# A change to a kernel

A Trainium2 kernel in raw Bass. Each change is traced through the code before it is run; then its result is given, and at the end why.

## The inputs

From the reference program:

~~~python
D_MODEL = 1024
BATCH = 1
SEQ = 256
DEPTH = 1
CONV_CH = 512
CONV_WIDTH = 31
N_HEADS = 8
HEAD_DIM = 64
ATTN_W = N_HEADS * HEAD_DIM
MOBA_BLOCK = 256
MOBA_TOPK = 3
Q_CHUNK = 128
N_EXPERTS = 32
TOP_K = 4
D_FF = D_MODEL
SWIGLU_LIMIT = 7.0
SWIGLU_ALPHA = 1.702
MOE_ROWS = 256
N_IN = 2 * CONV_CH + 3 * ATTN_W + 2 * D_MODEL
EPS = 1e-6
kernel_name = "hybrid_conformer_moba_moe_block"
_drawn_inputs = setup_inputs
def setup_inputs(seed: int = 0) -> dict:
    key = jax.random.key(seed)
    ks = jax.random.split(key, 20)
    L, D, C, A, E, F = DEPTH, D_MODEL, CONV_CH, ATTN_W, N_EXPERTS, D_FF
    n = jax.random.normal
    f32 = jnp.float32
    return {
        "x": n(ks[0], (BATCH, SEQ, D), f32),
        "norm1_g": 1.0 + 0.01 * n(ks[1], (L, D), f32),
        "w_in": n(ks[2], (L, D, N_IN), f32) * D ** -0.5,
        "b_gates": 0.01 * n(ks[3], (L, 2 * D), f32),
        "conv_dw": n(ks[4], (L, CONV_WIDTH, C), f32) * CONV_WIDTH ** -0.5,
        "conv_dw_b": 0.01 * n(ks[5], (L, C), f32),
        "conv_ln_g": 1.0 + 0.01 * n(ks[6], (L, C), f32),
        "conv_ln_b": 0.01 * n(ks[7], (L, C), f32),
        "w_conv_out": n(ks[8], (L, C, D), f32) * C ** -0.5,
        "q_norm_g": 1.0 + 0.01 * n(ks[9], (L, HEAD_DIM), f32),
        "k_norm_g": 1.0 + 0.01 * n(ks[10], (L, HEAD_DIM), f32),
        "w_attn_out": n(ks[11], (L, A, D), f32) * A ** -0.5,
        "w_out": n(ks[12], (L, D, D), f32) * D ** -0.5,
        "norm2_g": 1.0 + 0.01 * n(ks[13], (L, D), f32),
        "w_router": n(ks[14], (L, D, E), f32) * D ** -0.5,
        "b_router": 0.01 * n(ks[15], (L, E), f32),
        "w_up_gate": n(ks[16], (L, E, D, 2 * F), f32) * D ** -0.5,
        "b_up_gate": 0.01 * n(ks[17], (L, E, 2 * F), f32),
        "w_down": n(ks[18], (L, E, F, D), f32) * F ** -0.5,
        "b_down": 0.01 * n(ks[19], (L, E, D), f32),
    }
def setup_inputs(seed=0):
    import zlib
    import numpy as np
    out = dict(_drawn_inputs(seed))
    spreads = {}
    factors = {'norm1_g': 2.987,
     'b_gates': 8.0,
     'conv_dw_b': 8.72,
     'conv_ln_g': 68.217,
     'conv_ln_b': 76.35,
     'q_norm_g': 22.674,
     'k_norm_g': 8.0,
     'b_router': 10.332,
     'b_up_gate': 25.768,
     'b_down': 95.153,
     'norm2_g': 12.052}
    for name, (base, spread) in spreads.items():
        noise = np.random.default_rng([zlib.crc32(name.encode()), seed]).standard_normal(out[name].shape)
        drawn = base * np.exp(spread * noise) if base else spread * noise
        out[name] = __import__('jax').numpy.asarray(drawn.astype(out[name].dtype))
    for name, factor in factors.items():
        out[name] = (out[name] * factor).astype(out[name].dtype)
    return out
~~~

## The kernel

This version passes the check below. Parts that the changes do not touch are left out, as marked.

~~~python
import concourse.bass as bass
from concourse import mybir
from contextlib import ExitStack
F32 = mybir.dt.float32
F32R = mybir.dt.float32r
I32 = mybir.dt.int32
U32 = mybir.dt.uint32
ALU = mybir.AluOpType
ACT = mybir.ActivationFunctionType
AX = mybir.AxisListType
P = 128
T = 256
MT = T // P
D = 1024
KD = D // P
# ... lines 16 to 20 left out
E = 32
TOPK = 4
# ... lines 23 to 26 left out
SLOTS = 32
REP = P // SLOTS
WIDE = 64
MAX_TILES = T // SLOTS
ITEMS = TOPK * T // SLOTS + E
T_FIRST, T_EXPERT, T_TILE, T_ORDER = 0, E + 1, E + 1 + ITEMS, E + 1 + 2 * ITEMS
TABLE = T_ORDER + E
WIDE_FIRST, WIDE_EVERY = 7, 4
GROUPS = 9
UPS = 4
UPK = KD // UPS
FAR = 1e30
def hybrid_block(nc, x, norm1_g, w_in, b_gates, conv_dw, conv_dw_b, conv_ln_g, conv_ln_b, w_conv_out,
# ... lines 40 to 42 left out
    with ctx:
        def sb(name, shape, dt=F32):
            return ctx.enter_context(nc.sbuf_tensor(name, shape, dt))
        def sem(name):
            return ctx.enter_context(nc.semaphore(name))
        def sb_placed(name, columns):
            t = sb(name, [P, columns])
            return t, nc.sbuf_base - 4 * columns
        UP_EVEN, EVEN_AT = sb_placed("up_even", KD * 2 * FF)
        UP_ODD, ODD_AT = sb_placed("up_odd", KD * 2 * FF)
        DOWN_EVEN, DOWN_AT = sb_placed("down_even", KD * D)
# ... lines 54 to 62 stand in the diff
        def part(name, at, column, n):
            return nc.alloc_sbuf_tensor_at(name, [P, n], F32R, offset=at + 4 * column)
        w_lo = [part("w_lo0", E_AT, 0, 4096), part("w_lo1", DOWN_AT, 0, 4096), part("w_lo2", DOWN_AT, 4096, 4096)]
        w_hi = [part("w_hi0", EVEN_AT, 0, 4096), part("w_hi1", EVEN_AT, 4096, 4096)]
        u_r = [part(n, EVEN_AT, 8192 + 2048 * i, 2048)[:, :].rearrange("p (k t) -> p k t", k=KD)
               for i, n in enumerate(("u_hi", "u_lo"))]
        ao_r = [part(n, ODD_AT, 10240 + 1024 * i, 1024)[:, :].rearrange("p (k t) -> p k t", k=KC)
# ... lines 70 to 82 left out
        std_c = tmp(9344, 256)
        rstd_c = tmp(9600, 256)
        dist = tmp(9856, 384)
        qn = tmp(10240, 1024, a=MT)
        kn = tmp(11264, 1024, a=MT)
        vv = tmp(12288, 1024, a=MT)
        qT = tmp(13312, 1024, a=KC)
# ... lines 90 to 102 stand in the diff
        junk2 = REG_R[:, 0:1024]
        eq = REG_R[:, 512:768].rearrange("p (m j e) -> p m j e", m=MT, j=TOPK)
        eqg = REG_R[:, 768:1024].rearrange("p (m j e) -> p m j e", m=MT, j=TOPK)
        trow = REG_R[0:1, 1088:1088 + ITEMS]
        past = REG_R[0:E, 1024:1024 + ITEMS]
        ACT_A, ACT_B, ACT_C = [REG_M[:, 256 * i:256 * i + 256] for i in range(3)]
        YR = REG_M[:, 768:1280]
        actT = REG_R[:, 896:1152].rearrange("p (j s) -> p j s", j=2)
        XT = REG_R[:, 0:KD * SLOTS].rearrange("p (j c) -> p j c", j=2)
        XS = REG_R[:, KD * SLOTS:2 * KD * SLOTS]
        hot = REG_R[:, 512:512 + MT * SLOTS].rearrange("p (m s) -> p m s", m=MT)
        hotg = REG_R[:, 640:896].rearrange("p (m s) -> p m s", m=MT)
        outs = UP_EVEN[:, 0:2048].rearrange("p (m d) -> p m d", m=MT)
        bdown = UP_EVEN[0:E, 2048:2048 + D]
        gT = sb("gates_t", [E, T])
        wr = REG_M[:, 0:KD * E].rearrange("p (k e) -> p k e", k=KD)
        ident = sb("ident", [P, P])
        tri = REG_M[:, 768:768 + P]
        ones = REG_M[:, 896:896 + P]
        iota = sb("iota", [P, T])
        par = sb("par", [P, 38])
        g2c = sb("g2c", [P, KD])
        dwT = REG_M[:, 256:256 + KC * TAPS].rearrange("p (c w) -> p c w", c=KC)
        epst = sb("epst", [P, 1])
        st = sb("st", [P, 24])
        ssqk = sb("ssqk", [P, 2 * MT * HEADS])
        rqk = sb("rqk", [P, 2 * MT * HEADS])
        mx = sb("mx", [P, 2, 2])
# ... lines 131 to 138 left out
        gt4 = REG_M[:, 444:444 + MT * TOPK].rearrange("p (m j) -> p m j", m=MT)
        gate = sb("gate", [P, MT, E])
        msk = REG_M[:, 452:452 + MT * E].rearrange("p (m e) -> p m e", m=MT)
        pos = sb("pos", [P, MT, E])
        steps_over = REG_M[0:E, 548:548 + MAX_TILES]
# ... lines 144 to 146 left out
        before = REG_M[0:E, 562:562 + E]
# ... lines 148 to 151 left out
        cum = sb("cum", [1, TABLE], I32)
        pick = sb("pick", [P, E])
        quarter_of = sb("quarter_of", [P, P])
        gcur = sb("gcur", [P, MT])
        gslot = sb("gslot", [P, 1])
        bup = sb("bup", [P, 512])
        sel = sb("sel", [P, P])
# ... lines 159 to 163 left out
        bank = [ctx.enter_context(nc.psum_tensor(f"bank{i}", [P, 512], F32)) for i in range(8)]
        UP, ACT_T, GA, YB = bank[0:4]
        def up_columns(a, k, q):
            return up[a][:, k, :].rearrange("p (g f) -> p g f", g=2)[:, :, 256 * q:256 * q + 256]
# ... lines 168 to 170 left out
        def sems(names):
            return [sem(n) for n in names.split()]
        par_in, small_in, bup_in, bdown_in, out_sem = sems("par_in small_in bup_in bdown_in out_sem")
# ... lines 174 to 176 left out
        up_in = [[sem(f"up_in{a}_{c}") for c in range(UPS)] for a in range(2)]
        down_in = [[sem(f"down_in{a}_{c}") for c in range(4)] for a in range(2)]
        pool_const, expert_const = sems("pool_const expert_const")
        act_step, dve_step, pool_step = sems("act_step dve_step pool_step")
        bank_full = [sem(f"bank_full{i}") for i in range(4)]
        bank_free = [sem(f"bank_free{i}") for i in range(4)]
        ssx, rstd_ready, rstd_row, par_full, par_ready = sems("ssx rstd_ready rstd_row par_full par_ready")
        w_hi_ready, w_lo_ready, u_hi_ready, u_lo_ready = sems("w_hi_ready w_lo_ready u_hi_ready u_lo_ready")
        mix_hi, mix_lo, cv_hi, cv_lo, o_hi = sems("mix_hi mix_lo cv_hi cv_lo o_hi")
        q_copied, qk_std, rqk_ready, qk_scaled, qkT_full, qkT_ready = sems("q_copied qk_std rqk_ready qk_scaled qkT_full qkT_ready")
        s_full, s_read, nmx_ready, exp_done, rsm_ready = sems("s_full s_read nmx_ready exp_done rsm_ready")
# ... lines 188 to 195 stand in the diff
        down_done = [sem(f"down_done{c}") for c in range(4)]
        clip_ready, lin_ready, sigm_ready, act_ready, actT_full, actT_ready = sems(
            "clip_ready lin_ready sigm_ready act_ready actT_full actT_ready")
        y_high, y_ready, moe_step = sems("y_high y_ready moe_step")
        out_left, out_right = sems("out_left out_right")
        block = ctx.enter_context(nc.Block())
        win = w_in.rearrange("(k p) n -> p k n", p=P)
        stream = [(win[:, :, 512 * i:512 * i + 512], slots[i % 3].rearrange("p (k n) -> p k n", k=KD))
                  for i in range(GROUPS)]
        ATT_W, CONV_W, OUT_W = GROUPS, GROUPS + 1, GROUPS + 2
# ... lines 206 to 210 left out
        for half in range(2):
# ... lines 212 to 227 left out
        U_ATT = U_G + 2 * GROUPS + 2
        U_CONV = U_ATT + 4
        U_OUT = U_CONV + 4
        U_U2T = U_OUT + 4
        U_LOG = U_U2T + 4
        U_TAB = U_LOG + 1
        U_WIDE = U_TAB + 2
# ... lines 235 to 242 stand in the diff
        def full(eng, u):
            eng.wait_ge(bank_full[u % 4], u // 4 + 1)
        def freed(eng, u):
            eng.wait_ge(bank_free[u % 4], u // 4 + 1)
        def used(eng, i):
            full(eng, LAST_USE[i])
        @block.sync
        def _(sp):
            for m in range(MT):
                sp.dma_start(hx[:, m, :], x[m * P:(m + 1) * P, :]).then_inc(x_in[m], 16)
            sp.dma_start(dwr, conv_dw).then_inc(par_in, 16)
            sp.dma_start(rows[8:24, :], b_gates.rearrange("(r c) -> r c", c=P)).then_inc(par_in, 16)
            for r, src in ((36, q_norm_g), (37, k_norm_g)):
                sp.dma_start(rows[r:r + 1, :].rearrange("r (h d) -> r h d", h=2),
                             src.rearrange("(r h d) -> r h d", r=1, h=1).to_broadcast([1, 2, HD])).then_inc(par_in, 16)
# ... lines 258 to 262 left out
            def load_up(a, c, e):
                n = UPK * 2 * FF
                sp.dma_start(up_part(a, c), w_up_gate[e, :, :].rearrange("(p k) n -> p (k n)", k=KD)[:, n * c:n * c + n]
                             ).then_inc(up_in[a][c], 16)
            def load_down(a, c, e):
                sp.dma_start(down_part(a, c), w_down[e, 2 * c * P:(2 * c + 2) * P, :].rearrange("(p r) n -> p (r n)", r=2)
                             ).then_inc(down_in[a][c], 16)
            for i, (src, dst) in enumerate(stream):
                if i >= 3:
                    used(sp, i - 3)
                if i == 0:
                    for c in range(4):
                        sp.dma_start(dst[:, 2 * c:2 * c + 2, :], src[:, 2 * c:2 * c + 2, :]).then_inc(g0_in[c], 16)
                else:
# ... lines 277 to 282 stand in the diff
                if i == CONV_W:
                    sp.wait_ge(pv_done, HEADS)
                    load_up(1, 3, 1)
            sp.wait_ge(cv_lo, 1)
            load_up(1, 2, 1)
            used(sp, CONV_W)
# ... lines 289 to 291 left out
            sp.wait_ge(mix_ready, 4)
# ... lines 293 to 295 left out
            used(sp, OUT_W + 1)
            load_up(0, 0, 0)
            load_up(0, 2, 0)
            load_down(0, 2, 0)
            load_down(0, 3, 0)
            load_down(1, 2, 1)
# ... lines 302 to 310 stand in the diff
            def items_before(t):
                return sp.value_load(cum[0:1, bass.ds(t + T_FIRST, 1)], min_val=1, max_val=ITEMS - 1)
            def fetch_up(a, e, items):
                n = UPK * 2 * FF
                for c in range(UPS):
                    sp.wait_ge(up_done[c], items)
                    sp.dma_start(up_part(a, c), w_up_gate[bass.ds(e, 1), :, :].rearrange("e (p k) n -> p (e k n)", k=KD)[:, n * c:n * c + n]
                                 ).then_inc(up_in[a][c], 16)
            def fetch_down(a, e, items):
                for c in range(4):
                    sp.wait_ge(down_done[c], items)
                    sp.dma_start(down_part(a, c), w_down[bass.ds(e, 1), 2 * c * P:(2 * c + 2) * P, :].rearrange("e (p r) n -> p (e r n)", r=2)
                                 ).then_inc(down_in[a][c], 16)
# ... lines 324 to 330 left out
            sp.wait_ge(up_done[UPS - 1], items_before(E - 1))
            sp.dma_start(bdown, b_down).then_inc(bdown_in, 16)
            for m in range(MT):
                sp.wait_ge(out_left, m + 1)
                sp.wait_ge(out_right, m + 1)
                sp.dma_start(out[m * P:(m + 1) * P, :], outs[:, m, :]).then_inc(out_sem, 16)
            sp.wait_ge(out_sem, 16 * MT)
        @block.gpsimd
        def _(pool):
            nc.gpsimd.memset(ones[:], 1.0).then_inc(pool_step, 1)
            nc.gpsimd.memset(epst[:], EPS).then_inc(pool_step, 1)
            pool.wait_ge(pool_step, 2)
            nc.gpsimd.affine_select(out=ident[:], in_=ones[:], compare_op=ALU.is_equal, fill=0.0,
                                    base=0, pattern=[[-1, P]], channel_multiplier=1).then_inc(pool_const, 1)
            nc.gpsimd.affine_select(out=tri[:], in_=ones[:], compare_op=ALU.is_gt, fill=0.0,
                                    base=0, pattern=[[1, P]], channel_multiplier=-1).then_inc(pool_const, 1)
            nc.gpsimd.iota(iota[:], [[1, T]], base=0, channel_multiplier=0,
                           allow_small_or_imprecise_dtypes=True).then_inc(pool_const, 1)
# ... lines 349 to 374 left out
        def _(act):
            steps = [0]
            def step(ins):
                steps[0] += 1
                ins.then_inc(act_step, 1)
                act.wait_ge(act_step, steps[0])
# ... lines 381 to 437 left out
            for i in range(16):
# ... lines 439 to 447 left out
                if 0 <= h < HEADS:
                    act.wait_ge(nmx_ready, h + 1)
                    s = sc[h % 3]
                    nc.scalar.activation(s[:, 0:P], s[:, 0:P], ACT.Exp, bias=nmx[:, h % 2, 0:1], scale=HD ** -0.5,
                                         accum_out=sm[:, h % 2, 0:1]).then_inc(exp_done, 1)
                    nc.scalar.activation(s[:, P:3 * P], s[:, P:3 * P], ACT.Exp, bias=nmx[:, h % 2, 1:2], scale=HD ** -0.5,
                                         accum_out=sm[:, h % 2, 1:2]).then_inc(exp_done, 1)
                h = i - EXPS - 1
                if 0 <= h < HEADS:
                    act.wait_ge(rsm_ready, h + 1)
                    s = sc[h % 3]
                    nc.scalar.activation(s[:, 0:P], s[:, 0:P], ACT.Identity, scale=rsm[:, h % 2, 0:1]).then_inc(p_scaled, 1)
                    nc.scalar.activation(s[:, P:3 * P], s[:, P:3 * P], ACT.Identity, scale=rsm[:, h % 2, 1:2]).then_inc(p_scaled, 1)
                h = i - EXPS - 2
                if 0 <= h < HEADS:
# ... lines 463 to 465 left out
                    nc.scalar.activation(pT[h % 2], T_BANK[:, 0:384].rearrange("p (a b) -> p a b", a=3),
                                         ACT.Identity).then_inc(t_read, 1)
                c, odd = divmod(i - EXPS - 4, 2)
                if 0 <= c < KC and not odd:
                    act.wait_ge(pv_done, 2 * c + 2)
                    nc.scalar.activation(ao_r[0][:, c, :], O_BANK[:, 0:T], ACT.Identity).then_inc(o_hi, 1)
# ... lines 472 to 475 left out
            nc.scalar.activation(std_c, bank[U_VAR % 4][:, 0:T], ACT.Sqrt, bias=epst[:], scale=1.0 / CC).then_inc(bank_free[U_VAR % 4], 1)
# ... lines 477 to 483 left out
            nc.scalar.activation(cv_r[0], cv, ACT.Identity).then_inc(cv_hi, 1)
            full(act, U_ATT + 3)
            for b in range(2):
                weights_high(OUT_W, b)
            for b in range(4):
                act.wait_ge(mix_ready, b + 1)
                if b == 0:
                    full(act, LAST_USE[GROUPS - 1])
                nc.scalar.activation(u_r[0][:, 2 * b:2 * b + 2, :], mixT[:, 2 * b:2 * b + 2, :], ACT.Identity).then_inc(mix_hi, 1)
# ... lines 493 to 507 stand in the diff
                                           accum_out=st[:, 18 + m:19 + m])
            ins.then_inc(expg, 1)
            def rows_copied(n, src):
                act.wait_ge(gathered, n + 1)
                nc.scalar.activation(XS, src, ACT.Identity).then_inc(xs_ready, 1)
            rows_copied(0, GA[:, 0:256])
            act.wait_ge(cum_ready, 1)
            items = act.value_load(cum[0:1, E:E + 1], min_val=1, max_val=ITEMS - 1)
            with act.Fori(0, items) as n:
                act.wait_ge(clip_ready, n + 1)
                nc.scalar.activation(ACT_B, ACT_A, ACT.Sigmoid, scale=ALPHA).then_inc(sigm_ready, 1)
                rows_copied(n + 1, YB[:, 0:256])
                act.wait_ge(actT_full, n + 1)
                nc.scalar.activation(actT, ACT_T[:, 0:2 * P].rearrange("p (j s) -> p j s", j=2),
                                     ACT.Identity).then_inc(actT_ready, 1)
                act.wait_ge(down_done[3], n + 1)
                act.wait_ge(scattered, n + 1)
                nc.scalar.activation(YR, YB[:], ACT.Identity, scale=gslot[:]).then_inc(y_high, 1)
# ... lines 526 to 531 left out
            for m in range(MT):
                nc.scalar.activation(outs[:, m, 0:512], acc[2 * m][:], ACT.Identity).then_inc(out_left, 1)
        @block.vector
        def _(dve):
            steps = [0]
            def done(ins):
                steps[0] += 1
                ins.then_inc(dve_step, 1)
                return steps[0]
            def step(ins):
                dve.wait_ge(dve_step, done(ins))
            nc.vector.memset(ys[:].bitcast(F32), 0.0).then_inc(y_ready, 1)
            nc.vector.memset(hotT[:].bitcast(F32), 0.0).then_inc(hotT_ready, 1)
# ... lines 545 to 667 left out
            for b in range(4):
# ... lines 669 to 671 left out
                nc.vector.tensor_tensor(mixT[:, 2 * b:2 * b + 2, :], bank[u % 4][:].rearrange("p (a b) -> p a b", a=2),
                                        gates[:, 8 + 2 * b:10 + 2 * b, :], ALU.mult).then_inc(bank_free[u % 4], 1)
# ... lines 674 to 679 left out
            for b in range(4):
# ... lines 681 to 684 left out
                nc.vector.tensor_tensor(prod, bank[u % 4][:].rearrange("p (a b) -> p a b", a=2),
                                        gates[:, 2 * b:2 * b + 2, :], ALU.mult).then_inc(bank_free[u % 4], 1)
                freed(dve, u)
                freed(dve, U_ATT + b)
                nc.vector.tensor_tensor(mixT[:, 2 * b:2 * b + 2, :], mixT[:, 2 * b:2 * b + 2, :], prod, ALU.add).then_inc(mix_ready, 1)
# ... lines 690 to 694 left out
            def add_to_h(n, m):
# ... lines 696 to 698 left out
                nc.vector.tensor_tensor(hs, hs, bank[u % 4][:], ALU.add).then_inc(bank_free[u % 4], 1)
            for m in range(MT):
                add_to_h(0, m)
            for m in range(MT):
                add_to_h(1, m)
                for b in range(2):
                    u = U_U2T + 2 * m + b
                    full(dve, u)
                    nc.vector.tensor_tensor(u2T[:, 4 * b:4 * b + 4, m * P:(m + 1) * P],
# ... lines 708 to 719 stand in the diff
                                            slot.unsqueeze(1).to_broadcast([P, REP, SLOTS]),
                                            pos[:, m, e], None, ALU.is_equal).then_inc(rest_built, 1)
# ... lines 722 to 727 stand in the diff
                ins = nc.vector.scalar_tensor_tensor(lg[:, m, :], bank[U_LOG % 4][:, m * E:(m + 1) * E], st[:, 6 + m:7 + m],
                                                     brt[:], ALU.mult, ALU.add)
            ins.then_inc(bank_free[U_LOG % 4], 1)
            freed(dve, U_LOG)
            for m in range(MT):
                last = done(nc.vector.max(top[:, m, :], lg[:, m, :]))
            dve.wait_ge(dve_step, last)
            nc.vector.tensor_scalar(st[:, 16:18], top[:, :, 0], -1.0, None, ALU.mult).then_inc(v0_ready, 1)
            for m in range(MT):
                last = done(nc.vector.max_index(topi[:, m, :], top[:, m, :], lg[:, m, :]))
            dve.wait_ge(dve_step, last)
            step(nc.vector.tensor_copy(topf[:], topi[:]))
            full_shape = [P, MT, TOPK, E]
            step(nc.vector.tensor_tensor(eq, iota[:, 0:E].unsqueeze(1).unsqueeze(1).to_broadcast(full_shape),
                                         topf[:, :, 0:TOPK].unsqueeze(3).to_broadcast(full_shape), ALU.is_equal))
            nc.vector.tensor_reduce(msk[:], eq.rearrange("p m j e -> p m e j"), AX.X, ALU.add).then_inc(tab_ready, 1)
# ... lines 744 to 784 stand in the diff
            done(nc.vector.tensor_copy(cum[0:1, T_EXPERT:T_EXPERT + ITEMS], ib[0:1, 64:64 + ITEMS]))
            done(nc.vector.tensor_copy(cum[0:1, T_ORDER:T_ORDER + E], ib[0:1, 192:192 + E]))
            step(nc.vector.tensor_tensor(trow, iota[0:1, 0:ITEMS], ib[0:1, 128:128 + ITEMS], ALU.subtract))
            nc.vector.tensor_scalar(cum[0:1, T_TILE:T_TILE + ITEMS], trow, MAX_TILES - 1.0, None, ALU.min).then_inc(cum_ready, 1)
            def expert_of(n):
                return dve.value_load(cum[0:1, bass.ds(n + T_EXPERT, 1)], min_val=0, max_val=E - 1)
# ... lines 791 to 805 stand in the diff
                following = expert_of(n + 1)
                build_hot(slot_of(n + 1), bass.ds(following, 1))
                dve.wait_ge(up_done[UPS - 1], n + 1)
                nc.vector.tensor_scalar(ACT_A, UP[:, 0:256], LIMIT, None, ALU.min).then_inc(clip_ready, 1)
                nc.vector.tensor_scalar(ACT_C, UP[:, 256:512], LIMIT, -LIMIT, ALU.min, ALU.max).then_inc(lin_ready, 1)
                dve.wait_ge(lin_ready, n + 1)
                dve.wait_ge(clip_ready, n + 1)
                nc.vector.scalar_tensor_tensor(ACT_C, ACT_C, 1.0, ACT_A, ALU.add, ALU.mult).then_inc(moe_step, 1)
                dve.wait_ge(moe_step, 2 * n + 1)
                dve.wait_ge(sigm_ready, n + 1)
                nc.vector.tensor_tensor(ACT_A, ACT_C, ACT_B, ALU.mult).then_inc(act_ready, 1)
                build_sel(bass.ds(following, 1))
                dve.wait_ge(hotT_full, n + 1)
                nc.vector.tensor_copy(hotT[:], GA[:, 0:T].rearrange("p (m t) -> p m t", m=MT)).then_inc(moe_step, 1)
                nc.vector.tensor_copy(gslot[:], GA[:, T:T + 1]).then_inc(hotT_ready, 1)
                rows_to_xt(n + 1)
                dve.wait_ge(y_high, 2 * n + 2)
                dve.wait_ge(y_ready, n + 1)
# ... lines 824 to 826 left out
                ins.then_inc(y_ready, 1)
# ... lines 828 to 831 left out
        def _(pe):
            mm = nc.tensor.matmul
            def claim(u):
                if u >= 4:
                    freed(pe, u - 4)
# ... lines 837 to 840 left out
            pe.wait_ge(pool_const, 1)
# ... lines 842 to 945 left out
            def between(i):
# ... lines 947 to 952 left out
                if i == 11:
                    pe.wait_ge(cv_done, 1)
                    claim(U_MEAN)
                    product(bank[U_MEAN % 4][:, 0:T], lambda k: ones[:], lambda k: cv[:, k, :], KC).then_inc(bank_full[U_MEAN % 4], 1)
                if i == 13:
                    pe.wait_ge(sqr_ready, 1)
                    claim(U_VAR)
                    product(bank[U_VAR % 4][:, 0:T], lambda k: ones[:], lambda k: sq[:, k, :], KC).then_inc(bank_full[U_VAR % 4], 1)
# ... lines 961 to 965 left out
            for i in range(5, GROUPS):
                for b in range(2):
                    slot = 4 * (i - 5) + 2 * b
                    channel_group_bank(i, b, lambda: between(slot))
                    between(slot + 1)
            def branch(i, base, src, b):
# ... lines 972 to 980 left out
                ins.then_inc(bank_full[u % 4], 1)
# ... lines 982 to 987 left out
            token_group(OUT_W, U_OUT, lambda k: pe.wait_ge(mix_lo, k // 2 + 1))
            def transpose_h(m):
                freed(pe, U_OUT + m)
                freed(pe, U_OUT + 2 + m)
                for b in range(2):
                    u = U_U2T + 2 * m + b
# ... lines 994 to 1000 stand in the diff
                    freed(pe, U_U2T + 2 * m + b)
                return product(bank[U_LOG % 4][:, m * E:(m + 1) * E], lambda k: u2T[:, k, m * P:(m + 1) * P], lambda k: wr[:, k, :], KD)
            w = w_parts(OUT_W + 1)
            for b in range(2):
                split(OUT_W + 1, b)
            for m in range(MT):
                u = U_OUT + 2 + m
                claim(u)
                for b in range(2):
                    ins = product3(bank[u % 4][:, b * T:(b + 1) * T], lambda a, k: u_r[a][:, k, m * P:(m + 1) * P],
                                   lambda a, k: w[a][:, k, b * T:(b + 1) * T], KD)
                    if b == 1:
                        ins.then_inc(bank_full[u % 4], 1)
# ... lines 1014 to 1016 left out
            claim(U_LOG)
            logits(0)
            transpose_h(1)
            def seed(j):
                return mm(acc[j][:], ident[:], hx[:, j // 2, j % 2 * 512:(j % 2 + 1) * 512], start=True, stop=False, skip_group_check=True)
            seed(0)
# ... lines 1023 to 1032 stand in the diff
                for j in range(2):
                    ins = nc.tensor.transpose(GA[:, 256 + j * P:256 + (j + 1) * P], XS[:, j * P:(j + 1) * P], ident[:])
                ins.then_inc(xt_full, 1)
            pe.wait_ge(tab_ready, 1)
            claim(U_TAB)
            tb = bank[U_TAB % 4]
            mm(tb[:, 0:E], tri[:], msk[:, 0, :], start=True, stop=True)
            mm(tb[:, E:2 * E], ones[:], msk[:, 0, :], start=True, stop=False)
            mm(tb[:, E:2 * E], tri[:], msk[:, 1, :], start=False, stop=True)
            mm(tb[0:E, 2 * E:2 * E + 1], msk[:, 0, :], ones[:, 0:1], start=True, stop=False)
            mm(tb[0:E, 2 * E:2 * E + 1], msk[:, 1, :], ones[:, 0:1], start=False, stop=True).then_inc(bank_full[U_TAB % 4], 1)
# ... lines 1044 to 1069 stand in the diff
            mm(bank[U_ENDS % 4][0:E, 0:1], tri[0:E, 0:E], tiles, start=True, stop=False)
            mm(bank[U_ENDS % 4][0:E, 0:1], ident[0:E, 0:E], tiles, start=False, stop=True).then_inc(bank_full[U_ENDS % 4], 1)
            claim(U_ITEMS)
            ib = bank[U_ITEMS % 4]
            mm(ib[0:1, 0:E + 1], tiles, tri[0:E, 0:E + 1], start=True, stop=True)
            mm(ib[0:1, 192:192 + E], exp_col[:, 1:2], at_turn[:, 0:E], start=True, stop=True)
            freed(pe, U_ENDS)
            mm(ib[0:1, 64:64 + ITEMS], jump, past, start=True, stop=True)
            mm(ib[0:1, 128:128 + ITEMS], tiles, past, start=True, stop=True).then_inc(bank_full[U_ITEMS % 4], 1)
            def scatter():
                for m in range(MT):
# ... lines 1081 to 1131 stand in the diff
                    mm(acc[2 * m + n][:], gT[:, m * P:(m + 1) * P], bdown[:, n * 512:(n + 1) * 512],
                       start=False, stop=False, skip_group_check=True)
            items = pe.value_load(cum[0:1, E:E + 1], min_val=1, max_val=ITEMS - 1)
            pe.wait_ge(y_ready, items + 1)
            pe.wait_ge(hotT_ready, items + 1)
            scatter()
_INS = ["x", "norm1_g", "w_in", "b_gates", "conv_dw", "conv_dw_b", "conv_ln_g", "conv_ln_b", "w_conv_out",
# ... lines 1139 to 1155 left out
~~~

## The check

Each version is built for the chip and then run in the instruction-level simulator with its race detector on. The run must end, and the outputs must be finite and agree with the reference within bounds. A version can fail by a data race, a semaphore race, a deadlock, NaN or inf, wrong values, a read of memory that it has not written, or a refusal by the build. The simulator fills memory that was never written with NaN and refuses most reads of bytes that still belong to an earlier tile.

## Change 1, to the kernel above

~~~diff
--- before.py
+++ after.py
@@ -54,9 +54,9 @@
         DOWN_ODD, ODD_DOWN_AT = sb_placed("down_odd", KD * D)
         up = [r[:, :].rearrange("p (k n) -> p k n", k=KD) for r in (UP_EVEN, UP_ODD)]
         down = [r[:, :].rearrange("p (k n) -> p k n", k=KD) for r in (DOWN_EVEN, DOWN_ODD)]
-        REG_U, REG_H, REG_E = DOWN_ODD[:, 0:2048], DOWN_ODD[:, 2048:4096], DOWN_ODD[:, 4096:8192]
+        REG_U, REG_E = DOWN_ODD[:, 0:2048], DOWN_ODD[:, 4096:8192]
         E_AT = ODD_DOWN_AT + 4 * 4096
-        REG_N = sb("reg_n", [P, 2048])
+        REG_H = sb("reg_h", [P, 2048])
         REG_M = sb("reg_m", [P, 1280])
         REG_R = sb("reg_r", [P, 1152])
         slots = [REG_E, DOWN_EVEN[:, 0:4096], DOWN_EVEN[:, 4096:8192]]
@@ -90,13 +90,12 @@
         kT = tmp(14336, 1024, a=KC)
         pT = [tmp(15360 + 384 * i, 384, a=3) for i in range(2)]
         prod = REG_R[:, 0:512].rearrange("p (a b) -> p a b", a=2)
-        hx = REG_H.rearrange("p (m d) -> p m d", m=MT)
+        hx = REG_H[:, :].rearrange("p (m d) -> p m d", m=MT)
         uT = REG_U.rearrange("p (k t) -> p k t", k=KD)
         mixT = uT
         u2T = uT
-        def feature(m, k):
-            return hx[:, m, :].rearrange("t (f k) -> t k f", k=KD)[:, k, :]
-        u2 = REG_N[:, :].rearrange("p (m d) -> p m d", m=MT)
+        def features(m):
+            return hx[:, m, :].rearrange("t (f k) -> t k f", k=KD)
         rows = REG_R[0:38, 512:640]
         dwr = REG_R[0:TAPS, 0:512]
         sc = [REG_R[:, 384 * i:384 * i + 384] for i in range(3)]
@@ -188,8 +187,8 @@
         p_scaled, t_full, t_read, pv_done, o_read = sems("p_scaled t_full t_read pv_done o_read")
         a_ready, cv_done, sqr_ready, z_ready, sig_ready, cT_ready = sems("a_ready cv_done sqr_ready z_ready sig_ready cT_ready")
         gates_ready, mix_ready = sems("gates_ready mix_ready")
-        std2, rstd2, u2_ready, v0_ready, expg, tab_ready = sems("std2 rstd2 u2_ready v0_ready expg tab_ready")
-        gate_ready, wide_ready, cum_ready, seeded = sems("gate_ready wide_ready cum_ready seeded")
+        std2, rstd2, v0_ready, expg, tab_ready = sems("std2 rstd2 v0_ready expg tab_ready")
+        gate_ready, wide_ready, cum_ready = sems("gate_ready wide_ready cum_ready")
         hot_built, rest_built, sel_ready, gathered, xs_ready = sems("hot_built rest_built sel_ready gathered xs_ready")
         xt_full, xt_ready, scattered, hotT_full, hotT_ready = sems("xt_full xt_ready scattered hotT_full hotT_ready")
         up_done = [sem(f"up_done{c}") for c in range(UPS)]
@@ -235,8 +234,8 @@
         U_GT = U_TAB + 3
         U_KEYS = U_TAB + 4
         U_TURN = U_TAB + 6
-        U_ENDS = U_TAB + 7
-        U_ITEMS = U_TAB + 8
+        U_ENDS = U_TAB + 8
+        U_ITEMS = U_TAB + 10
         SCORES = 2
         EXPS = SCORES + 1
         LAST_USE = [group_use(i, 1) for i in range(GROUPS)] + [U_ATT + 3, U_CONV + 3, U_OUT + 1, U_OUT + 3]
@@ -277,6 +276,7 @@
                     sp.dma_start(dst, src).then_inc(slot_in[i % 3], 16)
                 if i == 5:
                     load_up(0, 3, 0)
+                    load_down(1, 1, 1)
                     for q in range(4):
                         sp.dma_start(bup[q * E:(q + 1) * E, :].rearrange("e (g f) -> e g f", g=2),
                                      b_up_gate.rearrange("e (g h f) -> e g h f", g=2, h=4)[:, :, q, :]).then_inc(bup_in, 16)
@@ -302,9 +302,6 @@
             load_down(1, 3, 1)
             full(sp, U_LOG)
             load_down(1, 0, 1)
-            sp.wait_ge(seeded, 1)
-            sp.wait_ge(u2_ready, MT)
-            load_down(1, 1, 1)
             sp.wait_ge(cum_ready, 1)
             def expert_of(t):
                 return sp.value_load(cum[0:1, bass.ds(t + T_ORDER, 1)], min_val=0, max_val=E - 1)
@@ -493,15 +490,16 @@
             full(act, U_CONV + 3)
             for b in range(2):
                 weights_high(OUT_W + 1, b)
+            step(nc.scalar.activation(st[:, 14:15], epst[:], ACT.Sqrt))
+            for m in range(MT):
+                freed(act, U_OUT + m)
+                step(nc.scalar.activation(junk2[:, 0:512], hx[:, m, 0:512], ACT.Square, accum_out=st[:, 22 + m:23 + m]))
+            step(nc.scalar.activation(st[:, 20:22], st[:, 22:24], ACT.Identity, bias=epst[:], scale=1.0 / D))
             for m in range(MT):
                 freed(act, U_OUT + 2 + m)
-                step(nc.scalar.activation(junk2, hx[:, m, :], ACT.Square, accum_out=st[:, 12 + m:13 + m]))
-            nc.scalar.activation(st[:, 14:16], st[:, 12:14], ACT.Sqrt, bias=epst[:], scale=1.0 / D).then_inc(std2, 1)
-            act.wait_ge(rstd2, 1)
-            used(act, OUT_W + 1)
-            for m in range(MT):
-                nc.scalar.activation(u2[:, m, :].rearrange("t (k f) -> t k f", k=KD), hx[:, m, :].rearrange("t (f k) -> t k f", k=KD),
-                                     ACT.Identity, scale=st[:, 6 + m:7 + m]).then_inc(u2_ready, 1)
+                step(nc.scalar.activation(junk2[:, 512:1024], hx[:, m, 512:1024], ACT.Square, accum_out=st[:, 12 + m:13 + m]))
+                nc.scalar.activation(st[:, 14 + m:15 + m], st[:, 12 + m:13 + m], ACT.Sqrt, bias=st[:, 20 + m:21 + m], scale=1.0 / D).then_inc(std2, 1)
+            nc.scalar.activation(junk2[:, 512:513], epst[:], ACT.Exp)
             act.wait_ge(v0_ready, 1)
             for m in range(MT):
                 ins = nc.scalar.activation(gt4[:, m, :], top[:, m, 0:TOPK], ACT.Exp, bias=st[:, 16 + m:17 + m],
@@ -708,12 +706,12 @@
                                             bank[u % 4][:].rearrange("p (a b) -> p a b", a=4),
                                             g2c[:, 4 * b:4 * b + 4].unsqueeze(2).to_broadcast([P, 4, P]),
                                             ALU.mult).then_inc(bank_free[u % 4], 1)
-            dve.wait_ge(std2, 1)
+            dve.wait_ge(std2, MT)
             nc.vector.reciprocal(st[:, 6:8], st[:, 14:16]).then_inc(rstd2, 1)
             dve.wait_ge(rstd2, 1)
             def build_hot(slot, e):
                 for m in range(MT):
-                    nc.vector.tensor_scalar(hot[:, m, :], slot, pos[:, m, e], None, ALU.is_equal).then_inc(hot_built, 1)
+                    nc.vector.tensor_scalar(hot[:, m, :], slot, pos[:, m, e], st[:, 6 + m:7 + m], ALU.is_equal, ALU.mult).then_inc(hot_built, 1)
             def build_rest(slot, e):
                 for m in range(MT):
                     nc.vector.tensor_scalar(hotg[:, m, :].rearrange("p (r s) -> p r s", r=REP),
@@ -722,6 +720,8 @@
                     nc.vector.tensor_scalar(gcur[:, m:m + 1], gate[:, m, e], 1.0, None, ALU.mult).then_inc(rest_built, 1)
             def build_sel(e):
                 nc.vector.tensor_scalar(sel[:], quarter_of[:], pick[:, e], None, ALU.mult).then_inc(sel_ready, 1)
+            dve.wait_ge(pool_const, 14)
+            build_sel(slice(0, 1))
             full(dve, U_LOG)
             dve.wait_ge(small_in, 32)
             for m in range(MT):
@@ -744,41 +744,47 @@
             dve.wait_ge(expg, 1)
             step(nc.vector.reciprocal(st[:, 18:20], st[:, 18:20]))
             step(nc.vector.tensor_tensor(gt4[:], gt4[:], st[:, 18:20].unsqueeze(2).to_broadcast([P, MT, TOPK]), ALU.mult))
-            step(nc.vector.tensor_tensor(eqg, eq, gt4[:].unsqueeze(3).to_broadcast(full_shape), ALU.mult))
-            nc.vector.tensor_reduce(gate[:], eqg.rearrange("p m j e -> p m e j"), AX.X, ALU.add).then_inc(gate_ready, 1)
+            eqg_done = done(nc.vector.tensor_tensor(eqg, eq, gt4[:].unsqueeze(3).to_broadcast(full_shape), ALU.mult))
             full(dve, U_TAB)
             tb = bank[U_TAB % 4]
             cn = tb[0:E, 2 * E:2 * E + 1]
             dve.wait_ge(expert_const, 4)
             nc.vector.tensor_scalar(wide[:], cn, float(WIDE), later[:], ALU.is_gt, ALU.mult).then_inc(wide_ready, 1)
+            dve.wait_ge(tab_ready, 1)
+            step(nc.vector.scalar_tensor_tensor(pos[:], tb[:, 0:2 * E].rearrange("p (m e) -> p m e", m=MT), 1.0, msk[:],
+                                                ALU.add, ALU.mult))
+            step(nc.vector.tensor_scalar(pos[:], pos[:], -1.0, None, ALU.add))
+            dve.wait_ge(dve_step, eqg_done)
+            build_hot(iota[:, 0:SLOTS], slice(0, 1))
             slot_starts = iota[0:E, 0:T].rearrange("e (k s) -> e k s", s=SLOTS)[:, 1:MAX_TILES, 0]
-            step(nc.vector.tensor_scalar(steps_over[:, 1:MAX_TILES], slot_starts, cn, None, ALU.is_lt))
+            nc.vector.tensor_scalar(steps_over[:, 1:MAX_TILES], slot_starts, cn, None, ALU.is_lt).then_inc(bank_free[U_TAB % 4], 1)
+            freed(dve, U_TAB)
             step(nc.vector.tensor_reduce(exp_col[:, 0:1], steps_over[:], AX.X, ALU.add))
-            dve.wait_ge(tab_ready, 1)
-            nc.vector.scalar_tensor_tensor(pos[:], tb[:, 0:2 * E].rearrange("p (m e) -> p m e", m=MT), 1.0, msk[:],
-                                           ALU.add, ALU.mult).then_inc(bank_free[U_TAB % 4], 1)
-            freed(dve, U_TAB)
-            step(nc.vector.tensor_scalar(pos[:], pos[:], -1.0, None, ALU.add))
             full(dve, U_WIDE)
             w = bank[U_WIDE % 4][0:E, 0:1]
             step(nc.vector.scalar_tensor_tensor(key[:, 0:1], exp_col[:, 1:2], -2.0, w, ALU.add, ALU.subtract))
             step(nc.vector.tensor_scalar(key[:, 1:2], w, float(WIDE_EVERY), WIDE_FIRST + 0.5, ALU.mult, ALU.add))
             step(nc.vector.tensor_scalar(key[:, 2:3], key[:, 1:2], key[:, 0:1], wide[:], ALU.subtract, ALU.mult))
             nc.vector.tensor_tensor(key[:, 3:4], key[:, 2:3], key[:, 0:1], ALU.add).then_inc(bank_free[U_WIDE % 4], 1)
-            full(dve, U_GT)
-            nc.vector.tensor_copy(gT[:], bank[U_GT % 4][0:E, 0:T]).then_inc(bank_free[U_GT % 4], 1)
-            build_hot(iota[:, 0:SLOTS], slice(0, 1))
+            nc.vector.tensor_reduce(gate[:], eqg.rearrange("p m j e -> p m e j"), AX.X, ALU.add).then_inc(gate_ready, 1)
             freed(dve, U_WIDE)
+            def rows_to_xt(n):
+                dve.wait_ge(xt_full, n + 1)
+                nc.vector.tensor_tensor(XT.rearrange("p j (q s) -> p j q s", q=REP),
+                                        GA[:, 256:512].rearrange("p (j q s) -> p j q s", j=2, q=REP),
+                                        g2c.rearrange("p (q j) -> p j q", j=2).unsqueeze(3).to_broadcast([P, 2, REP, SLOTS]),
+                                        ALU.mult).then_inc(xt_ready, 1)
             full(dve, U_KEYS)
             step(nc.vector.tensor_scalar(before[:], bank[U_KEYS % 4][0:E, 0:E], key[:, 3:4], None, ALU.is_lt))
             step(nc.vector.tensor_reduce(turn[:], before[:], AX.X, ALU.add))
             nc.vector.tensor_scalar(at_turn[:], iota[0:E, 0:E + 1], turn[:], None, ALU.is_equal).then_inc(bank_free[U_KEYS % 4], 1)
+            full(dve, U_GT)
+            nc.vector.tensor_copy(gT[:], bank[U_GT % 4][0:E, 0:T]).then_inc(bank_free[U_GT % 4], 1)
+            rows_to_xt(0)
             full(dve, U_TURN)
             nc.vector.tensor_copy(by_turn[:], bank[U_TURN % 4][0:E, 0:2]).then_inc(bank_free[U_TURN % 4], 1)
             full(dve, U_ENDS)
             nc.vector.tensor_scalar(past, iota[0:E, 0:ITEMS], bank[U_ENDS % 4][0:E, 0:1], None, ALU.is_ge).then_inc(bank_free[U_ENDS % 4], 1)
-            dve.wait_ge(pool_const, 14)
-            build_sel(slice(0, 1))
             full(dve, U_ITEMS)
             ib = bank[U_ITEMS % 4]
             done(nc.vector.tensor_copy(cum[0:1, T_FIRST:T_FIRST + E + 1], ib[0:1, 0:E + 1]))
@@ -791,15 +797,7 @@
             def slot_of(n):
                 j = dve.value_load(cum[0:1, bass.ds(n + T_TILE, 1)], min_val=0, max_val=MAX_TILES - 1)
                 return iota[:, bass.ds(j * SLOTS, SLOTS)]
-            def rows_to_xt(n):
-                dve.wait_ge(xt_full, n + 1)
-                nc.vector.tensor_tensor(XT.rearrange("p j (q s) -> p j q s", q=REP),
-                                        GA[:, 256:512].rearrange("p (j q s) -> p j q s", j=2, q=REP),
-                                        g2c.rearrange("p (q j) -> p j q", j=2).unsqueeze(3).to_broadcast([P, 2, REP, SLOTS]),
-                                        ALU.mult).then_inc(xt_ready, 1)
             dve.wait_ge(cum_ready, 1)
-            dve.wait_ge(seeded, 1)
-            rows_to_xt(0)
             items = dve.value_load(cum[0:1, E:E + 1], min_val=1, max_val=ITEMS - 1)
             with dve.Fori(0, items) as n:
                 build_rest(slot_of(n), bass.ds(expert_of(n), 1))
@@ -994,7 +992,7 @@
                     claim(u)
                     for j in range(4):
                         k = 4 * b + j
-                        ins = nc.tensor.transpose(bank[u % 4][:, j * P:(j + 1) * P], feature(m, k), ident[:])
+                        ins = nc.tensor.transpose(bank[u % 4][:, j * P:(j + 1) * P], features(m)[:, k, :], ident[:])
                     ins.then_inc(bank_full[u % 4], 1)
             def logits(m):
                 for b in range(2):
@@ -1023,10 +1021,11 @@
             logits(1).then_inc(bank_full[U_LOG % 4], 1)
             seed(1)
             seed(2)
+            seed(3)
             def gather(o):
                 for m in range(MT):
                     for q in range(REP):
-                        ins = mm(o[q * SLOTS:(q + 1) * SLOTS, 0:256], hot[:, m, :], u2[:, m, q * 256:q * 256 + 256],
+                        ins = mm(o[q * SLOTS:(q + 1) * SLOTS, 0:256].rearrange("s (k f) -> s k f", k=2), hot[:, m, :], features(m)[:, 2 * q:2 * q + 2, :],
                                  start=(m == 0), stop=(m == MT - 1))
                 ins.then_inc(gathered, 1)
             def rows_transposed():
@@ -1044,26 +1043,30 @@
             pe.wait_ge(wide_ready, 1)
             claim(U_WIDE)
             mm(bank[U_WIDE % 4][0:E, 0:1], tri[0:E, 0:E], wide[:], start=True, stop=True).then_inc(bank_full[U_WIDE % 4], 1)
-            pe.wait_ge(gate_ready, 1)
-            claim(U_GT)
-            for m in range(MT):
-                ins = mm(bank[U_GT % 4][0:E, m * P:(m + 1) * P], gate[:, m, :], ident[:], start=True, stop=True)
-            ins.then_inc(bank_full[U_GT % 4], 1)
-            seed(3).then_inc(seeded, 1)
+            pe.wait_ge(hot_built, MT)
+            gather(GA)
             freed(pe, U_WIDE)
             claim(U_KEYS)
             mm(bank[U_KEYS % 4][0:E, 0:E], key[:, 3:4].to_broadcast([E, E]), ident[0:E, 0:E], start=True, stop=True).then_inc(bank_full[U_KEYS % 4], 1)
-            pe.wait_ge(hot_built, MT)
-            pe.wait_ge(u2_ready, MT)
-            gather(GA)
+            pe.wait_ge(gate_ready, 1)
+            claim(U_GT)
+            for m in range(MT):
+                ins = mm(bank[U_GT % 4][0:E, m * P:(m + 1) * P], gate[:, m, :], ident[:], start=True, stop=True)
+            ins.then_inc(bank_full[U_GT % 4], 1)
+            pe.wait_ge(xs_ready, 1)
+            rows_transposed()
             freed(pe, U_KEYS)
             claim(U_TURN)
             o = bank[U_TURN % 4]
             mm(o[0:E, 0:1], at_turn[:, 0:E], exp_col[:, 0:1], start=True, stop=True)
             mm(o[0:E, 1:2], at_turn[:, 0:E], exp_col[:, 2:3], start=True, stop=False)
             mm(o[0:E, 1:2], at_turn[:, 1:E + 1], exp_col[:, 1:2], start=False, stop=True).then_inc(bank_full[U_TURN % 4], 1)
-            pe.wait_ge(xs_ready, 1)
-            rows_transposed()
+            def bias(n):
+                pe.wait_ge(sel_ready, n + 1)
+                mm(UP[:], sel[:], bup[:], start=True, stop=False, skip_group_check=True)
+            freed(pe, U_GT)
+            pe.wait_ge(bup_in, 64)
+            bias(0)
             freed(pe, U_TURN)
             claim(U_ENDS)
             tiles, jump = by_turn[:, 0:1], by_turn[:, 1:2]
@@ -1081,51 +1084,57 @@
                     for half in range(2):
                         ins = mm(acc[2 * m + half][:], hotT[:, m, :], ys[:, half, :], start=False, stop=False, skip_group_check=True)
                 ins.then_inc(scattered, 1)
-            pe.wait_ge(bup_in, 64)
-            pe.wait_ge(cum_ready, 1)
-            with pe.Fori(0, E // 2) as pair:
+            def tile(n, a, pair):
+                pe.wait_ge(xt_ready, n + 1)
+                for k in range(KD):
+                    if k % UPK == 0:
+                        pe.wait_ge(up_in[a][k // UPK], 16 * pair + 16)
+                    for q in range(REP):
+                        ins = mm(UP[q * SLOTS:(q + 1) * SLOTS, :], XT[:, k % 2, k // 2 * SLOTS:(k // 2 + 1) * SLOTS], up_columns(a, k, q),
+                                 start=False, stop=(k == KD - 1), skip_group_check=True)
+                    if k % UPK == UPK - 1:
+                        ins.then_inc(up_done[k // UPK], 1)
+                pe.wait_ge(y_ready, n + 1)
+                pe.wait_ge(hotT_ready, n + 1)
+                scatter()
+                pe.wait_ge(rest_built, 2 * MT * n + 2 * MT)
+                for m in range(MT):
+                    nc.tensor.transpose(GA[:, m * P:(m + 1) * P], hotg[:, m, :], ident[:])
+                mm(GA[:, T:T + 1], hotg[:, 0, :], gcur[:, 0:1], start=True, stop=False)
+                mm(GA[:, T:T + 1], hotg[:, 1, :], gcur[:, 1:2], start=False, stop=True).then_inc(hotT_full, 1)
+                pe.wait_ge(hot_built, MT * n + 2 * MT)
+                gather(YB)
+                pe.wait_ge(act_ready, n + 1)
+                for j in range(2):
+                    ins = nc.tensor.transpose(ACT_T[:, j * P:(j + 1) * P], ACT_A.rearrange("p (f j) -> p j f", j=2)[:, j, :], ident[:])
+                ins.then_inc(actT_full, 1)
+                bias(n + 1)
+                pe.wait_ge(xs_ready, n + 2)
+                pe.wait_ge(hotT_ready, n + 2)
+                rows_transposed()
+                pe.wait_ge(actT_ready, n + 1)
+                for c in range(4):
+                    pe.wait_ge(down_in[a][c], 16 * pair + 16)
+                    for j in range(2):
+                        for half in range(2):
+                            row = (2 * half + j) * SLOTS
+                            ins = mm(YB[row:row + SLOTS, :], actT[:, j, c * SLOTS:(c + 1) * SLOTS],
+                                     down[a][:, 2 * c + j, half * 512:(half + 1) * 512], start=(c == 0), stop=(c == 3), skip_group_check=True)
+                    ins.then_inc(down_done[c], 1)
+            def tiles_of(e, a, pair):
+                first = pe.value_load(cum[0:1, bass.ds(e, 1)], min_val=0, max_val=ITEMS - 1)
+                end = pe.value_load(cum[0:1, bass.ds(e + 1, 1)], min_val=1, max_val=ITEMS - 1)
+                with pe.Fori(first, end) as n:
+                    tile(n, a, pair)
+            end = pe.alloc_register("first_end")
+            with pe.Fori(0, end) as n:
+                tile(n, 0, 0)
+                pe.wait_ge(cum_ready, 1)
+                pe.reg_load(end, cum[0:1, 1:2])
+            tiles_of(1, 1, 0)
+            with pe.Fori(1, E // 2) as pair:
                 for a in range(2):
-                    e = pe.snap(2 * pair + a)
-                    first = pe.value_load(cum[0:1, bass.ds(e, 1)], min_val=0, max_val=ITEMS - 1)
-                    end = pe.value_load(cum[0:1, bass.ds(e + 1, 1)], min_val=1, max_val=ITEMS - 1)
-                    with pe.Fori(first, end) as n:
-                        pe.wait_ge(xt_ready, n + 1)
-                        pe.wait_ge(sel_ready, n + 1)
-                        mm(UP[:], sel[:], bup[:], start=True, stop=False, skip_group_check=True)
-                        for k in range(KD):
-                            if k % UPK == 0:
-                                pe.wait_ge(up_in[a][k // UPK], 16 * pair + 16)
-                            for q in range(REP):
-                                ins = mm(UP[q * SLOTS:(q + 1) * SLOTS, :], XT[:, k % 2, k // 2 * SLOTS:(k // 2 + 1) * SLOTS], up_columns(a, k, q),
-                                         start=False, stop=(k == KD - 1), skip_group_check=True)
-                            if k % UPK == UPK - 1:
-                                ins.then_inc(up_done[k // UPK], 1)
-                        pe.wait_ge(y_ready, n + 1)
-                        pe.wait_ge(hotT_ready, n + 1)
-                        scatter()
-                        pe.wait_ge(rest_built, 2 * MT * n + 2 * MT)
-                        for m in range(MT):
-                            nc.tensor.transpose(GA[:, m * P:(m + 1) * P], hotg[:, m, :], ident[:])
-                        mm(GA[:, T:T + 1], hotg[:, 0, :], gcur[:, 0:1], start=True, stop=False)
-                        mm(GA[:, T:T + 1], hotg[:, 1, :], gcur[:, 1:2], start=False, stop=True).then_inc(hotT_full, 1)
-                        pe.wait_ge(hot_built, MT * n + 2 * MT)
-                        gather(YB)
-                        pe.wait_ge(act_ready, n + 1)
-                        for j in range(2):
-                            ins = nc.tensor.transpose(ACT_T[:, j * P:(j + 1) * P], ACT_A.rearrange("p (f j) -> p j f", j=2)[:, j, :], ident[:])
-                        ins.then_inc(actT_full, 1)
-                        pe.wait_ge(xs_ready, n + 2)
-                        pe.wait_ge(hotT_ready, n + 2)
-                        rows_transposed()
-                        pe.wait_ge(actT_ready, n + 1)
-                        for c in range(4):
-                            pe.wait_ge(down_in[a][c], 16 * pair + 16)
-                            for j in range(2):
-                                for half in range(2):
-                                    row = (2 * half + j) * SLOTS
-                                    ins = mm(YB[row:row + SLOTS, :], actT[:, j, c * SLOTS:(c + 1) * SLOTS],
-                                             down[a][:, 2 * c + j, half * 512:(half + 1) * 512], start=(c == 0), stop=(c == 3), skip_group_check=True)
-                            ins.then_inc(down_done[c], 1)
+                    tiles_of(pe.snap(2 * pair + a), a, pair)
             pe.wait_ge(bdown_in, 16)
             for m in range(MT):
                 for n in range(2):
~~~

### Trace

1. Hunks in order.
 - REG_N disappears; REG_H becomes its own `[P, 2048]` buffer, and columns 2048:4096 of DOWN_ODD are released.
 - `hx` moves to REG_H; `feature` becomes `features`; `u2` is deleted.
 - Semaphores `u2_ready` and `seeded` are deleted.
 - U_ENDS becomes U_TAB+8, U_ITEMS U_TAB+10.
 - `load_down(1, 1, 1)` moves to `i == 5`.
 - ACT: the squares split in halves through `junk2`, `st` columns 20:24 are used, and a bare Exp goes into `junk2[:, 512:513]`.
 - DVE: `std2` wait becomes MT; `hot` is scaled by rstd; `build_sel`, `build_hot`, the gate reduce, the gT copy and `rows_to_xt(0)` are reordered.
 - PE: seed(3) is earlier, gather reads `features`, bias moves out of the tile head, and the first expert loops on a register `first_end`.

2. Space: one 2048-column buffer goes and one comes, so growth is nil. `down_part(1, 1)` is a quarter of 8192 columns, 2048:4096 by the old REG_H slice, which no longer holds `hx`. `REG_U` is 0:2048 and `REG_E` 4096:8192, so the early load meets neither. The body of `down_part` is left out. The removed `seeded` and `u2_ready` waits protected hx in that region, and hx is gone from it.

3. Unit numbering. Bank b counts with `u // 4 + 1`, so a bank's units must be consecutive. The offsets from U_TAB are 0, 2, 3, 4, 6, 8, 10. Residue 0: TAB, KEYS, ENDS (0, 4, 8), no gap. Residue 2: WIDE, TURN, ITEMS (2, 6, 10), no gap. Residue 3: GT only. Residue 1: none. U_G is left out; if U_TAB is residue 1, residue 1 above is bank 2 (GA), GT is bank 0 (UP), ENDS bank 1, ITEMS bank 3. That layout agrees with `freed(pe, U_GT)` standing before `bias(0)`. `claim(U_ENDS)` then waits for KEYS and `claim(U_ITEMS)` for TURN. Counts agree.

4. Could GA be written while its last unit is being read? `logits(1)` does `freed(pe, U_U2T + 2 * m + b)` for the m=1 pair, and `gather(GA)` follows it on PE. The ACT copy raises xs_ready to 1, PE waits `xs_ready, 1` before `rows_transposed()`, and DVE waits xt_full 1. In tile 0 the GA transposes follow `xt_ready, 1`. Ordered.

5. Norm values. `hx[:, m, 0:512]` is squared after `freed(act, U_OUT + m)`; the right half after `freed(act, U_OUT + 2 + m)`. The bias is sumsq_left/D + eps and the Sqrt adds sumsq_right/D, so `st[14+m]` is right. Each Sqrt increments std2, and DVE waits for MT = 2. The dummy Sqrt into `st[:, 14:15]` is inside `step`, so the later write is ordered after it. `hot` times `st[6+m]` gives the scaling that u2 carried, and `features(m)[:, 2q:2q+2, :]` gives 256 columns in k-then-f order, as u2's slice did. Both pointer scalars are fp32.

6. The new unstepped instruction is `nc.scalar.activation(junk2[:, 512:513], epst[:], ACT.Exp)`. It carries neither `step` nor `then_inc`. `junk2 = REG_R[:, 0:1024]`, so it writes REG_R column 512 on all 128 partitions. Who else writes that column? `eq = REG_R[:, 512:768]`, whose first element is column 512. DVE writes it in `step(nc.vector.tensor_tensor(eq, ...))`.
 Is DVE ordered after the Exp? Waits on DVE before eq: `std2, MT`, `rstd2`, `pool_const, 14`, `full(dve, U_LOG)`, `small_in, 32`, `freed(dve, U_LOG)`, and its own dve_step values. The std2 increments belong to the Sqrt instructions, which stand before the Exp in ACT's stream. U_LOG comes from PE, whose printed logits path reads u2T and wr and waits on nothing later than the Exp on ACT.
 The first ACT increment after the Exp is on `expg`, and ACT waits for `v0_ready` before those activations. DVE emits v0_ready before eq but waits for `expg` only after eq and the msk reduction. So nothing runs from the Exp's completion to the eq write.

7. Could the left-out lines supply that edge? The Exp itself has no increment, so an edge must come from a later ACT instruction; the next printed ones are the gt4 exponentials ending in `expg`. The DVE stretch from std2 through the eq write is printed in full across the diff and the listing. No edge can exist. Both accesses are writes on different engines, and the Trainium skill's architecture page says that engines run in parallel and are ordered only by semaphores. If the Exp came last, expert 0's first eq entry would become exp(EPS), about 1, spoiling msk.
 The Exp has slack in practice, since DVE passes several instructions first, but a table load precedes it; the ScalarE page gives about 2.7 microseconds for a set switch after Sqrt. Slack is not order.

8. `hot` at 512:576 also overlaps eq. `build_hot` follows `tab_ready` (the msk reader) and `dve_step, eqg_done` (the eqg reader), closing both. eqg at 768:1024 is read by the gate reduce; hotg (640:896) is written only in the loop, after `full(dve, U_GT)`, which depends on `gate_ready`. Ordered.

9. Bias counting. The initial build_sel gives sel_ready 1; trip n adds one to n+2. `bias(n + 1)` waits n+2, after `act_ready, n + 1`, which follows DVE's UP reads. DVE overwrites sel only after `up_done[UPS - 1]` reaches n+1, later than bias(n) on PE. First, middle and last trips are alike; the last bias is simply left unused. PE's wait sits after hotT_full's increment and DVE needs nothing past it to reach `build_sel`, so no cycle appears.

10. First-expert loop. `end` is loaded at the end of trip 0 by `pe.reg_load(end, cum[0:1, 1:2])`, after `cum_ready`. Whether `Fori` tests before the first trip is not printed; a test at the bottom makes this sound, since expert 0 has min_val 1 tiles. In trip 0 YB is written after `hot_built` 4, which DVE raises after cum_ready, so ITEMS' bank has been read.

11. Weighing: spaces, bank units, norm arithmetic and bias counts close. The Fori register stays unknown. The write to REG_R column 512 by the bare Exp has no order against DVE's eq write on any schedule, and the race detector is expected to name that pair first.

Verdict before the run: it fails with a data race (chance of passing: 27 in 100).

### Result

The version failed with a data race.

~~~text
RaceCondition: Single-core race (core 0)
WRITE(reg_r) without proper synchronization with prior op WRITE(reg_r) which is Activation instruction #156, but this WRITE is only synchronized with Activation instructions through #155.
Prior Instruction I-619 : ACT Activation out=[dt.float32@reg_r_set+512:[[1152, 128], [1, 1]]] in=[dt.float32@epst_set:[[1, 128], [1, 1]], 0, 1, 0] func=ActivationFunctionType.Exp 
Current Instruction I-1201 : DVE TensorTensor wait:S[dve_step]>=147 out=[dt.float32@reg_r_set+512:[[1152, 128], [1, 256]]] in=[dt.float32@iota_set:[[256, 128], [0, 2], [0, 4], [1, 32]], dt.float32@reg_m_set+649:[[1280, 128], [8, 2], [1, 4], [0, 32]]] op=AluOpType.is_equal  update:S[dve_step]++1
~~~

## Trying a fix

Step 6 found it: I-619 is the bare Exp, ACT #156, into `reg_r` column 512; I-1201 is DVE's `eq` write, ordered only through ACT #155. A repair that keeps the early Exp needs an edge or a private target. Column 22 of `st` serves, since its last printed use, the stepped Identity, is complete.

~~~diff
--- before.py
+++ after.py
@@ -500,5 +500,5 @@
                 step(nc.scalar.activation(junk2[:, 512:1024], hx[:, m, 512:1024], ACT.Square, accum_out=st[:, 12 + m:13 + m]))
                 nc.scalar.activation(st[:, 14 + m:15 + m], st[:, 12 + m:13 + m], ACT.Sqrt, bias=st[:, 20 + m:21 + m], scale=1.0 / D).then_inc(std2, 1)
-            nc.scalar.activation(junk2[:, 512:513], epst[:], ACT.Exp)
+            nc.scalar.activation(st[:, 22:23], epst[:], ACT.Exp)
             act.wait_ge(v0_ready, 1)
             for m in range(MT):
~~~

The Exp leaves `reg_r`, so of ACT's writes in this stretch DVE's `eq` write meets only the squares, which the `std2` waits cover. On `st` column 22 the Square's accumulator write and the Identity's read are both waited for through `act_step`, and no printed line uses it later. A left-out use of that column is unlikely. The larger risk is the first-expert loop, whose register `end` has no printed value before trip 0, and any fault that this race hid. Chance of passing: 80 in 100.

The patched version passed the check.

The run confirms that moving the Exp's output to `st[:, 22:23]` removes the reported race and that the check finds no other fault; the patched version was not run on a chip. It cures the fault by removing the overlapping write and adds no ordering. The early Exp and its place in the stream stay, so nothing is given up. The forecast's "unlikely" about a left-out use of that column is a guess at unprinted lines.

## Why change 1 failed

The rule is in the Trainium skill's architecture page: engines run independently and only semaphores order them. Before the change, each write that ACT made to `junk2` in this stretch was a Square inside `step`, complete before the Sqrt that raised `std2`, and no ACT write to `junk2` stood between that Sqrt and `expg`.

A chip is exposed too. If the Exp's write landed after the VectorE write, the entry for expert 0 of `m` 0, choice 0 would become about 1 on every partition, and `msk` or `gate` could be wrong. VectorE runs several instructions first, so a late Exp is possible rather than certain; this was not run on a chip.

The trace in hindsight. The forecast before the run was right, and step 6 decided it.

One sentence is loosely worded, though the count made from it is right. Step 3: "so a bank's units must be consecutive". `full` and `freed` test `u // 4 + 1`, so a bank's units must be four apart; the step's own lists 0, 4, 8 and 2, 6, 10 are.

Step 3's bank assignment rested on left-out U_G, and step 10 left `Fori`'s first test open. Step 2 leaned on the unprinted `down_part`. The failing message settles none of these; the patched version's pass shows them accepted by the check, since the patch leaves those lines alone.

To carry over. When an instruction is added only for its side effect, such as an early activation with a discarded result, find every view that overlaps its scratch output. Check that each later reader or writer on another engine is ordered after it, directly or through a third engine, by a wait for an increment on it, on a later compute instruction of its engine or on an explicit drain there, and that the instruction itself is ordered after the earlier accesses to those bytes.
